# Overlap of the attention start-up and of the layer tail: Exp table preload, Q copies, first score maximum, input-transpose copies and final MoE evacuation

A Trainium2 kernel in raw Bass, reviewed for correctness before it was run.

## The reference

~~~python
import math
import jax, jax.numpy as jnp
from jax import lax
import numpy as np
D_MODEL = 1024
BATCH = 1
SEQ = 256
DEPTH = 2
N_HEADS = 16
N_KV_HEADS = 4
HEAD_DIM = D_MODEL // N_HEADS
KV_GROUP = N_HEADS // N_KV_HEADS
QKV_DIM = (N_HEADS + 2 * N_KV_HEADS) * HEAD_DIM
SCALE = HEAD_DIM ** -0.5
GRID_W = 64
ROPE_THETA = 10000.0
ROPE_AXIS_DIM = HEAD_DIM // 2
Q_BLOCK = 128
WINDOW = 128
N_MIXERS = 2
N_REL_BUCKETS = 32
REL_MAX_DIST = 128
N_GROUPS = 4
EXPERTS_PER_GROUP = 4
N_EXPERTS = N_GROUPS * EXPERTS_PER_GROUP
TOP_K_IN_GROUP = 2
D_EXPERT = D_MODEL // 2
NORM_EPS = 1e-6
NEG_INF = -1e30
kernel_name = 'hybrid_axial_window_gqa_hier_moe_encoder'
def rmsnorm(x, g):
    xf = x.astype(jnp.float32)
    y = xf * lax.rsqrt(jnp.mean(xf * xf, axis=-1, keepdims=True) + NORM_EPS)
    return (y * g.astype(jnp.float32)).astype(x.dtype)
def rope_tables(pos):
    half = ROPE_AXIS_DIM // 2
    freqs = ROPE_THETA ** (-(jnp.arange(half, dtype=jnp.float32) * 2.0 / ROPE_AXIS_DIM))
    ang = pos.astype(jnp.float32)[:, None] * freqs[None, :]
    return jnp.cos(ang), jnp.sin(ang)
def apply_rope_1d(x, cos, sin):
    half = x.shape[-1] // 2
    xf = x.astype(jnp.float32)
    x1, x2 = xf[..., :half], xf[..., half:]
    c = cos[None, :, None, :]
    s = sin[None, :, None, :]
    return jnp.concatenate([x1 * c - x2 * s, x2 * c + x1 * s], axis=-1).astype(x.dtype)
def apply_axial_rope(x, row_cs, col_cs):
    xr = apply_rope_1d(x[..., :ROPE_AXIS_DIM], *row_cs)
    xc = apply_rope_1d(x[..., ROPE_AXIS_DIM:], *col_cs)
    return jnp.concatenate([xr, xc], axis=-1)
def t5_bucket(rel):
    nb = N_REL_BUCKETS // 2
    max_exact = nb // 2
    ret = jnp.where(rel > 0, nb, 0)
    n = jnp.abs(rel)
    large = max_exact + (jnp.log(jnp.maximum(n, 1).astype(jnp.float32) / max_exact)
                         / math.log(REL_MAX_DIST / max_exact) * (nb - max_exact)).astype(jnp.int32)
    large = jnp.minimum(large, nb - 1)
    return ret + jnp.where(n < max_exact, n, large)
def global_attention(q, k, v):
    B, S = q.shape[0], q.shape[1]
    nb = S // Q_BLOCK
    qb = q.reshape(B, nb, Q_BLOCK, N_KV_HEADS, KV_GROUP, HEAD_DIM).transpose(1, 0, 2, 3, 4, 5)
    def block(qblk):
        s = jnp.einsum('bqhgd,bkhd->bhgqk', qblk, k, preferred_element_type=jnp.float32) * SCALE
        p = jax.nn.softmax(s, axis=-1)
        return jnp.einsum('bhgqk,bkhd->bqhgd', p.astype(v.dtype), v)
    o = lax.map(block, qb)
    return o.transpose(1, 0, 2, 3, 4, 5).reshape(B, S, N_HEADS * HEAD_DIM)
def _band(t, nb):
    tb = t.reshape(nb, Q_BLOCK, N_KV_HEADS, HEAD_DIM)
    tp = jnp.pad(tb, ((1, 1), (0, 0), (0, 0), (0, 0)))
    return jnp.concatenate([tp[:-2], tp[1:-1], tp[2:]], axis=1)
def window_attention(q, k, v, rel_bias, sink):
    B, S = q.shape[0], q.shape[1]
    nb = S // Q_BLOCK
    rel = jnp.arange(3 * Q_BLOCK)[None, :] - Q_BLOCK - jnp.arange(Q_BLOCK)[:, None]
    bias = rel_bias.astype(jnp.float32)[:, t5_bucket(rel)]
    bias = bias.reshape(N_KV_HEADS, KV_GROUP, Q_BLOCK, 3 * Q_BLOCK)
    key_pos = jnp.arange(nb)[:, None] * Q_BLOCK + jnp.arange(3 * Q_BLOCK)[None, :] - Q_BLOCK
    valid = (jnp.abs(rel) <= WINDOW)[None] & ((key_pos >= 0) & (key_pos < S))[:, None, :]
    sink_f = sink.astype(jnp.float32).reshape(1, N_KV_HEADS, KV_GROUP, 1, 1)
    def one_seq(args):
        qs, ks, vs = args
        qb = qs.reshape(nb, Q_BLOCK, N_KV_HEADS, KV_GROUP, HEAD_DIM)
        kb, vb = _band(ks, nb), _band(vs, nb)
        s = jnp.einsum('nqhgd,nkhd->nhgqk', qb, kb, preferred_element_type=jnp.float32) * SCALE
        s = jnp.where(valid[:, None, None], s + bias[None], NEG_INF)
        sink_col = jnp.broadcast_to(sink_f, s.shape[:-1] + (1,))
        p = jax.nn.softmax(jnp.concatenate([s, sink_col], axis=-1), axis=-1)[..., :-1]
        o = jnp.einsum('nhgqk,nkhd->nqhgd', p.astype(vs.dtype), vb)
        return o.reshape(S, N_HEADS * HEAD_DIM)
    return lax.map(one_seq, (q, k, v))
def hier_moe(x, w_group, w_expert, w1, w3, w2):
    B, S, D = x.shape
    t = x.reshape(B * S, D)
    g_prob = jax.nn.softmax(jnp.einsum('td,dg->tg', t, w_group, preferred_element_type=jnp.float32), axis=-1)
    g_top, g_idx = lax.top_k(g_prob, 1)
    e_logits = jnp.einsum('td,de->te', t, w_expert, preferred_element_type=jnp.float32)
    e_logits = e_logits.reshape(-1, N_GROUPS, EXPERTS_PER_GROUP)
    e_in = jnp.einsum('tge,tg->te', e_logits, jax.nn.one_hot(g_idx[:, 0], N_GROUPS, dtype=jnp.float32))
    e_top, e_idx = lax.top_k(e_in, TOP_K_IN_GROUP)
    e_w = jax.nn.softmax(e_top, axis=-1) * g_top
    expert_id = g_idx * EXPERTS_PER_GROUP + e_idx
    combine = jnp.einsum('tk,tke->te', e_w, jax.nn.one_hot(expert_id, N_EXPERTS, dtype=jnp.float32)).astype(t.dtype)
    y = jnp.zeros_like(t)
    for e in range(N_EXPERTS):
        h = jax.nn.silu(t @ w1[e]) * (t @ w3[e])
        y = y + combine[:, e:e + 1] * (h @ w2[e])
    return y.reshape(B, S, D)
def setup_inputs(seed: int = 0) -> dict:
    key = jax.random.key(seed)
    ks = jax.random.split(key, 16)
    f32 = jnp.float32
    nrm = lambda k, shape, scale: jax.random.normal(k, shape, f32) * scale
    return {
        'x': nrm(ks[0], (BATCH, SEQ, D_MODEL), 1.0),
        'ln_mix': 1.0 + nrm(ks[1], (DEPTH, D_MODEL), 0.02),
        'w_qkv': nrm(ks[2], (DEPTH, D_MODEL, QKV_DIM), D_MODEL ** -0.5),
        'q_norm': 1.0 + nrm(ks[3], (DEPTH, HEAD_DIM), 0.02),
        'k_norm': 1.0 + nrm(ks[4], (DEPTH, HEAD_DIM), 0.02),
        'w_o': nrm(ks[5], (DEPTH, N_HEADS * HEAD_DIM, D_MODEL), (N_HEADS * HEAD_DIM) ** -0.5),
        'rel_bias': nrm(ks[6], (N_HEADS, N_REL_BUCKETS), 0.5),
        'sinks': nrm(ks[7], (DEPTH // N_MIXERS, N_HEADS), 0.5),
        'ln_ffn': 1.0 + nrm(ks[8], (DEPTH, D_MODEL), 0.02),
        'w_group': nrm(ks[9], (DEPTH, D_MODEL, N_GROUPS), D_MODEL ** -0.5),
        'w_expert': nrm(ks[10], (DEPTH, D_MODEL, N_EXPERTS), D_MODEL ** -0.5),
        'w1': nrm(ks[11], (DEPTH, N_EXPERTS, D_MODEL, D_EXPERT), D_MODEL ** -0.5),
        'w3': nrm(ks[12], (DEPTH, N_EXPERTS, D_MODEL, D_EXPERT), D_MODEL ** -0.5),
        'w2': nrm(ks[13], (DEPTH, N_EXPERTS, D_EXPERT, D_MODEL), D_EXPERT ** -0.5),
    }
def reference(x, ln_mix, w_qkv, q_norm, k_norm, w_o, rel_bias, sinks, ln_ffn, w_group, w_expert, w1, w3, w2):
    B, S, _ = x.shape
    rows_n = S // GRID_W
    rows = jnp.repeat(jnp.arange(rows_n), GRID_W)
    cols = jnp.tile(jnp.arange(GRID_W), rows_n)
    row_cs = rope_tables(rows)
    col_cs = rope_tables(cols)
    nq = N_HEADS * HEAD_DIM
    nk = N_KV_HEADS * HEAD_DIM
    for i in range(DEPTH):
        h = rmsnorm(x, ln_mix[i])
        qkv = h @ w_qkv[i]
        q = rmsnorm(qkv[..., :nq].reshape(B, S, N_HEADS, HEAD_DIM), q_norm[i])
        k = rmsnorm(qkv[..., nq:nq + nk].reshape(B, S, N_KV_HEADS, HEAD_DIM), k_norm[i])
        v = qkv[..., nq + nk:].reshape(B, S, N_KV_HEADS, HEAD_DIM)
        if i % N_MIXERS == 0:
            q = apply_axial_rope(q, row_cs, col_cs)
            k = apply_axial_rope(k, row_cs, col_cs)
            o = global_attention(q, k, v)
        else:
            o = window_attention(q, k, v, rel_bias, sinks[i // N_MIXERS])
        x = x + o @ w_o[i]
        x = x + hier_moe(rmsnorm(x, ln_ffn[i]), w_group[i], w_expert[i], w1[i], w3[i], w2[i])
    return x
_drawn_inputs = setup_inputs
def setup_inputs(seed=0):
    import zlib
    import numpy as np
    out = dict(_drawn_inputs(seed))
    spreads = {}
    factors = {'ln_mix': 8.0, 'q_norm': 3.485, 'k_norm': 8.0, 'sinks': 8.0}
    for name, (base, spread) in spreads.items():
        noise = np.random.default_rng([zlib.crc32(name.encode()), seed]).standard_normal(out[name].shape)
        drawn = base * np.exp(spread * noise) if base else spread * noise
        out[name] = __import__('jax').numpy.asarray(drawn.astype(out[name].dtype))
    for name, factor in factors.items():
        out[name] = (out[name] * factor).astype(out[name].dtype)
    return out
~~~

## The kernel before

This version passed the check below.

Parts that the change does not touch are left out, as marked.

~~~python
from contextlib import ExitStack
import concourse.bass as bass
import numpy as np
from concourse import mybir
F32 = mybir.dt.float32
I32 = mybir.dt.int32
ALU = mybir.AluOpType
ACT = mybir.ActivationFunctionType
AX = mybir.AxisListType.X
P = 128
D = 1024
SEQ = 256
TT = SEQ // P
KB = D // P
DEPTH = 2
HEADS, KV_HEADS, HD = 16, 4, 64
NQ, NKV = HEADS * HD, KV_HEADS * HD
QKV = NQ + 2 * NKV
SCALE = HD ** -0.5
EPS = 1e-6
NEG = -1e30
WINDOW = 128
BUCKETS = 32
GROUPS, PER_GROUP = 4, 4
EXPERTS = GROUPS * PER_GROUP
DE = 512
FB = DE // P
PAIRS = EXPERTS // 2
SLOTS = 64
ROUNDS = SEQ // SLOTS
UNIT = 4096
LOGITS = GROUPS + EXPERTS
REL = 2 * SEQ
STEPS = 2 * TT
SLICES = 2 * STEPS
DUOS = 2 * SLICES
# ... lines 37 to 60 left out
def encoder(nc, x, ln_mix, w_qkv, q_norm, k_norm, w_o, rel_bias, sinks, ln_ffn, w_group, w_expert,
            w1, w3, w2, table, spread, out):
    with ExitStack() as ctx:
        def sb(name, shape, dt=F32):
            return ctx.enter_context(nc.sbuf_tensor(name, shape, dt))
        def sem(name):
            return ctx.enter_context(nc.semaphore(name))
        x_sb = sb("x_sb", [P, TT, D])
        ring = sb("ring", [P, 6, UNIT])
        attw = sb("attw", [P, 5, UNIT])
        work = sb("work", [P, UNIT])
        TABLE = table.shape[1]
        consts = sb("consts", [P, TABLE])
        ones = sb("ones", [P, P])
        ropet = sb("ropet", [P, 2, 2, TT, HD])
        wr = sb("wr", [P, KB, LOGITS])
        gqk = sb("gqk", [P, DEPTH, 2, HD])
        gains = sb("gains", [P, 2 * DEPTH, KB])
        sink = sb("sink", [P, HEADS])
        stat = sb("stat", [P, 70])
        posm = sb("posm", [P, TT, EXPERTS])
        comb = sb("comb", [P, TT, EXPERTS])
        flag = sb("flag", [P, DEPTH], I32)
        ps = ctx.enter_context(nc.psum_tensor("ps", [P, 8, 512], F32))
        bias_dram = nc.dram_tensor("bias_rows", (HEADS, REL), F32, kind="Internal").ap()
        o = 0
        ident, o = consts[:, o:o + P], o + P
        flip, o = consts[:, o:o + P], o + P
        before, o = consts[:, o:o + P], o + P
        slot_no, o = consts[:, o:o + SLOTS], o + SLOTS
        group_no, o = consts[:, o:o + EXPERTS], o + EXPERTS
        rope_raw = consts[:, o:TABLE].rearrange("p (w t a s) -> p w t a s", w=2, t=TT, a=2)
        def ring_w13(which, e):
            return ring[:, 2 * which + e, :].rearrange("p (k f) -> p k f", k=KB)
        def ring_w2(e):
            return ring[:, 4 + e, :].rearrange("p (k f) -> p k f", k=FB)
        wqkv = [attw[:, u, :].rearrange("p (k f) -> p k f", k=KB) for u in range(3)]
# ... lines 98 to 106 left out
        pT = [attw[:, 0, o:o + 1024].rearrange("p (c t q) -> p c t q", c=2, t=TT) for o in (2048, 1024)]
        qT = attw[:, 1, 0:2048].rearrange("p (a t j q) -> p a t j q", a=2, t=TT, j=4)
        prob = attw[:, 1, 2048:4096].rearrange("p (b h k) -> p b h k", b=4, h=2)
        xT = work[:, 0:2048].rearrange("p (k t) -> p k t", k=KB)
# ... lines 111 to 128 left out
        top_at = work[:, 3840:3840 + 8 * 2 * TT].bitcast(mybir.dt.uint32)
        ssq, ms, root, rstd = stat[:, 0:2], stat[:, 2:4], stat[:, 4:6], stat[:, 6:8]
        ms_r2 = stat[:, 8:10]
        hs, hm, hr, hrq = (stat[:, 10 + 8 * n:18 + 8 * n] for n in range(4))
        mx, nb, sm, sd, se, rc, rs = (stat[:, 42 + 4 * n:46 + 4 * n].rearrange("p (b h) -> p b h", b=2) for n in range(7))
        x_landed = [sem(f"x_landed{tt}") for tt in range(TT)]
        table_landed, small_landed = sem("table_landed"), sem("small_landed")
# ... lines 136 to 138 left out
        wo_landed = sem("wo_landed")
        even_landed = [sem(f"even_landed{u}") for u in range(5)]
        odd_landed = [sem(f"odd_landed{u}") for u in range(5)]
        last_landed = sem("last_landed")
        bias_written, out_written = sem("bias_written"), sem("out_written")
        bias_landed = [sem(f"bias_landed{b}") for b in range(4)]
        consts_set, gains_turned, gains_ready = sem("consts_set"), sem("gains_turned"), sem("gains_ready")
        bias_made, bias_copied, rope_ready = sem("bias_made"), sem("bias_copied"), sem("rope_ready")
        squared, ms_ready, root_ready, rstd_ready = sem("squared"), sem("ms_ready"), sem("root_ready"), sem("rstd_ready")
        xt_done, xt_copied = sem("xt_done"), sem("xt_copied")
        qkv_done, sq_done, hms_ready, hroot_ready = sem("qkv_done"), sem("sq_done"), sem("hms_ready"), sem("hroot_ready")
        qkn_ready, turned, turn_copied = sem("qkn_ready"), sem("turned"), sem("turn_copied")
        scored, max_ready, exp_done, p_ready = sem("scored"), sem("max_ready"), sem("exp_done"), sem("p_ready")
        pt_done, pt_copied, pv_done, o_copied = sem("pt_done"), sem("pt_copied"), sem("pv_done"), sem("o_copied")
        wo_done, attn_added = sem("wo_done"), sem("attn_added")
        logits_done, exp_in, exp_out, sel_ready = sem("logits_done"), sem("exp_in"), sem("exp_out"), sem("sel_ready")
        pos_done, routed, flag_ready = sem("pos_done"), sem("routed"), sem("flag_ready")
        moe_out_dve, moe_out_act = sem("moe_out_dve"), sem("moe_out_act")
        dve_step, act_step = sem("dve_step"), sem("act_step")
        class MoeSems:
            def __init__(self, tag, credit):
                self.pg_built = sem(tag + "pg_built")
                self.pc_built = sem(tag + "pc_built")
                self.gathered = sem(tag + "gathered")
                self.xg_copied = sem(tag + "xg_copied")
                self.pc_turned = sem(tag + "pc_turned")
                self.pct_copied = sem(tag + "pct_copied")
                self.w1_used = sem(tag + "w1_used")
                self.w3_used = sem(tag + "w3_used")
                self.silu_done = sem(tag + "silu_done")
                self.h_ready = sem(tag + "h_ready")
                self.ht_done = sem(tag + "ht_done")
                self.ht_copied = sem(tag + "ht_copied")
                self.w2_used = sem(tag + "w2_used")
                self.y0_copied = sem(tag + "y0_copied")
                self.y1_copied = sem(tag + "y1_copied")
                self.scattered = sem(tag + "scattered")
                self.credit = credit
        main = MoeSems("m_", 0)
        extra = [MoeSems(f"x{L}_", 1) for L in range(DEPTH)]
        extra_landed = [sem(f"extra_landed{L}") for L in range(DEPTH)]
        SMALL = 16 * 5
# ... lines 181 to 188 left out
        def _(sp):
# ... lines 190 to 212 left out
            def load_over(L, i, load_pair, mine, others, done, others_done):
                n = PAIRS * L + i + 1
                sp.wait_ge(main.w1_used, n)
                load_pair(L, i + 2, (0,))
                sp.wait_ge(others[4], others_done)
                load_pair(L, i + 2, (1,))
                sp.wait_ge(main.w3_used, n)
                load_pair(L, i + 2, (2,))
                sp.wait_ge(mine[1], done)
                load_pair(L, i + 2, (3,))
                sp.wait_ge(main.w2_used, 2 * n)
                load_pair(L, i + 2, (4,))
            xv = x.rearrange("b (t p) d -> p (b t) d", p=P)
# ... lines 226 to 238 left out
            for L in range(DEPTH):
# ... lines 240 to 250 left out
                if L + 1 < DEPTH:
                    sp.wait_ge(main.w1_used, n)
                    load_wqkv(L + 1, 0)
                    load_wqkv(L + 1, 1)
                    sp.wait_ge(main.w3_used, n)
                    load_wqkv(L + 1, 2)
                    load_wo(L + 1, 0)
                    sp.wait_ge(main.w2_used, 2 * n)
                    load_wo(L + 1, 1)
                with sp.If(more_rounds(sp, L)):
                    with sp.Fori(0, ROUNDS - 1) as r:
                        with sp.Fori(0, PAIRS) as i:
                            sp.wait_ge(extra[L].w2_used, r * (2 * PAIRS) + 2 * i + 1)
                            for u in range(6):
                                load_unit(L, i, u, extra_landed[L])
                    sp.wait_ge(extra[L].scattered, (ROUNDS - 1) * PAIRS)
                if L + 1 < DEPTH:
                    load_even(L + 1, 0, range(5))
# ... lines 269 to 278 left out
        def _(pool):
# ... lines 280 to 282 left out
            for L in range(DEPTH):
                for w, g in enumerate((q_norm, k_norm)):
                    pool.dma_start(gqk[:, L, w, :], g[L:L + 1, :].broadcast_to([P, HD])).then_inc(small_landed, 16)
            pool.dma_start(sink[:, :], sinks.broadcast_to([P, HEADS])).then_inc(small_landed, 16)
# ... lines 287 to 291 left out
            pool.wait_ge(qkn_ready, 6 * (DEPTH - 1))
            for u in range(DUOS):
                s, b = divmod(u, 4)
                tt, a = divmod(s, 2)
                c, jj = b % 2, b // 2
                h = 8 * a + 4 * c + 2 * jj
                if u >= 4:
                    pool.wait_ge(max_ready, DUOS + u - 3)
                start = h * REL + P - P * tt
                tile = bass.AP(tensor=bias_dram.tensor, offset=start, ap=[[1, P], [REL, 2], [1, SEQ]])
                pool.dma_start(bias_sb[b], tile).then_inc(bias_landed[b], 16)
        @block.scalar
        def _(act):
# ... lines 305 to 323 left out
            for L in range(DEPTH):
                square_x(2 * L)
                if L == 0:
                    act.wait_ge(bias_made, 1)
                    act.copy(bias_rows, ps[0:HEADS, 3, 0:REL]).then_inc(bias_copied, 1)
                for g in range(6):
                    nh = KV_HEADS if g < 2 else 8
                    act.wait_ge(qkv_done, 6 * L + g + 1)
                    if g == 0:
                        act.wait_ge(rstd_ready, 2 * L + 1)
                    if L == 0 and g == 0:
                        act.wait_ge(bias_written, 16)
                    if 6 * L + g:
                        act.wait_ge(hms_ready, 6 * L + g)
                    act.activation(sq[:, 0:nh * HD], ps[:, g, 0:nh * HD], ACT.Square).then_inc(sq_done, 1)
                    act.wait_ge(hms_ready, 6 * L + g + 1)
                    act.activation(hr[:, 0:nh], hm[:, 0:nh], ACT.Sqrt).then_inc(hroot_ready, 1)
                    if g == 3:
                        act.wait_ge(turned, 5 * L + 1)
                        act.copy(kT.rearrange("p a t -> p (a t)"), ps[:, 6, :]).then_inc(turn_copied, 1)
                    if g == 4:
                        act.wait_ge(turned, 5 * L + 2)
                        act.copy(qT[:, 0, 0].rearrange("p j q -> p (j q)"), ps[:, 7, :]).then_inc(turn_copied, 1)
                for n, (a, tt) in enumerate(((0, 1), (1, 0), (1, 1))):
                    act.wait_ge(turned, 5 * L + 3 + n)
                    act.copy(qT[:, a, tt].rearrange("p j q -> p (j q)"), ps[:, 6 + n % 2, :]).then_inc(turn_copied, 1)
                def copy_probs(u):
                    v, c = divmod(u, 2)
                    act.wait_ge(pt_done, DUOS * L + u + 1)
                    if v >= 2:
                        act.wait_ge(pv_done, SLICES * L + v - 1)
                    act.copy(pT[v % 2][:, c],
                             ps[:, 4 + u % 2, :].rearrange("p (t q) -> p t q", t=TT)).then_inc(pt_copied, 1)
                for u in range(DUOS):
                    act.wait_ge(max_ready, DUOS * L + u + 1)
                    if u >= 4:
                        act.wait_ge(pt_done, DUOS * L + u - 3)
                    for h in range(2):
                        src, scale = (ps[:, u % 4, 256 * h:256 * h + 256], SCALE) if L == 0 else (prob[:, u % 4, h, :], 1.0)
                        last = act.activation(prob[:, u % 4, h, :], src, ACT.Exp, bias=nb[:, u % 2, h:h + 1],
                                              scale=scale, accum_out=sm[:, u % 2, h:h + 1])
                    if L == 1:
                        last = act.activation(se[:, u % 2, :], sd[:, u % 2, :], ACT.Exp)
                    last.then_inc(exp_done, 1)
                    if u >= 2:
                        copy_probs(u - 2)
                copy_probs(DUOS - 2)
                copy_probs(DUOS - 1)
                square_x(2 * L + 1)
                for n in range(2):
                    act.wait_ge(exp_in, 2 * L + n + 1)
                    if n == 0:
                        act.activation(rt[8][:, 0:TT * GROUPS], rt[8][:, 0:TT * GROUPS], ACT.Exp).then_inc(exp_out, 1)
                    else:
                        act.activation(rt[9][:, 0:TT], rt[9][:, 0:TT], ACT.Exp).then_inc(exp_out, 1)
                def moe_pair(m, R, i, load_last=False):
                    n = PAIRS * R + i
                    act.wait_ge(m.w1_used, n + 1)
                    act.activation(h_sb, ps[:, 6, :], ACT.Silu).then_inc(m.silu_done, 1)
                    act.wait_ge(m.ht_done, n + 1)
                    act.copy(hT.rearrange("p k s -> p (k s)"), ps[:, 6, :]).then_inc(m.ht_copied, 1)
                    act.wait_ge(m.pc_turned, n + 1)
                    act.copy(pcT.rearrange("p t c -> p (t c)"), ps[:, 5, 0:TT * P]).then_inc(m.pct_copied, 1)
                    act.wait_ge(m.w2_used, 2 * n + 2 + m.credit)
                    if load_last:
                        act.dma_start(ring_w2(1), w2v[L, 2 * i + 3]).then_inc(last_landed, 16)
                    act.copy(y_sb[:, 512:1024], ps[:, 5, :]).then_inc(m.y1_copied, 1)
                with act.Fori(0, PAIRS - 1) as i:
                    moe_pair(main, L, i, load_last=True)
                moe_pair(main, L, PAIRS - 1)
                with act.If(more_rounds(act, L)):
                    with act.Fori(0, ROUNDS - 1) as r:
                        with act.Fori(0, PAIRS) as i:
                            moe_pair(extra[L], r, i)
                    act.wait_ge(extra[L].scattered, (ROUNDS - 1) * PAIRS)
                act.wait_ge(main.scattered, PAIRS * (L + 1))
                for half in range(2):
                    act.copy(x_sb[:, 1, 512 * half:512 * half + 512], ps[:, 2 + half, :]).then_inc(moe_out_act, 1)
        @block.vector
        def _(dve):
# ... lines 404 to 431 left out
            def inverse_rms(n):
                dve.wait_ge(root_ready, n + 1)
                dve.reciprocal(rstd, root).then_inc(rstd_ready, 1)
                dve.wait_ge(rstd_ready, n + 1)
            def copy_xt(n, only=None):
                for tt in range(TT) if only is None else [only]:
                    for kh in range(2):
                        dve.wait_ge(xt_done, 4 * n + 2 * tt + kh + 1)
                        g = gains[:, n // 2 + DEPTH * (n % 2), 4 * kh:4 * kh + 4].unsqueeze(2).broadcast_to([P, 4, P])
                        dve.tensor_tensor(xT[:, 4 * kh:4 * kh + 4, P * tt:P * tt + P],
                                          ps[:, 4 + 2 * tt + kh, :].rearrange("p (k q) -> p k q", k=4), g,
                                          ALU.mult).then_inc(xt_copied, 1)
            def head_norm(L, g):
                tt, part = g % 2, g // 2
                nh = KV_HEADS if part == 0 else 8
                w = nh * HD
                dve.wait_ge(sq_done, 6 * L + g + 1)
                step(dve.tensor_reduce(hs[:, 0:nh], sq[:, 0:w].rearrange("p (h d) -> p h d", h=nh), AX, ALU.add))
                dve.tensor_scalar(hm[:, 0:nh], hs[:, 0:nh], ms_r2[:, tt:tt + 1], EPS, ALU.mult, ALU.add).then_inc(hms_ready, 1)
                dve.wait_ge(hroot_ready, 6 * L + g + 1)
                step(dve.reciprocal(hrq[:, 0:nh], hr[:, 0:nh]))
                step(dve.tensor_scalar(hs[:, 0:nh], hrq[:, 0:nh], rstd[:, tt:tt + 1], None, ALU.mult))
                heads = lambda ap: ap[:, 0:w].rearrange("p (h d) -> p h d", h=nh)
                step(dve.tensor_tensor(heads(t0), heads(ps[:, g, :]), hs[:, 0:nh].unsqueeze(2).broadcast_to([P, nh, HD]), ALU.mult))
                if part == 0:
                    dve.wait_ge(qkv_done, 6 * L + 2)
                    dve.tensor_scalar(vv[:, tt, :], ps[:, g, 256:512], rstd[:, tt:tt + 1], None, ALU.mult)
                    dst = kn[:, tt, :].rearrange("p (h d) -> p h d", h=nh)
                    shaped = lambda ap: ap[:, 0:w].rearrange("p (h d) -> p h d", h=nh)
                else:
                    slot = 2 * (part - 1) + tt
                    if slot >= 2:
                        dve.wait_ge(turned, 5 * L + slot)
                    dst = qn[:, slot % 2, :].rearrange("p (j c d) -> p c j d", j=4, c=2)
                    shaped = lambda ap: ap[:, 0:w].rearrange("p (c j d) -> p c j d", j=4, c=2)
                which = 0 if part else 1
                if L == 0:
                    C, S = ropet[:, which, 0, tt, :], ropet[:, which, 1, tt, :]
                    step(dve.tensor_tensor(heads(t1), heads(t0), C.unsqueeze(1).broadcast_to([P, nh, HD]), ALU.mult))
                    split = lambda ap: ap[:, 0:w].rearrange("p (h a f s) -> p h a f s", h=nh, a=2, f=2)
                    Sf = S.rearrange("p (a f s) -> p a f s", a=2, f=2)
                    for f in range(2):
# ... lines 474 to 478 left out
                else:
# ... lines 480 to 485 left out
                    ins.then_inc(qkn_ready, 1)
            def duo_max(L, u):
                bank = ps[:, u % 4, :].rearrange("p (h k) -> p h k", h=2)
                dve.wait_ge(scored, DUOS * L + u + 1)
                if L == 0:
                    step(dve.tensor_reduce(mx[:, u % 2, :], bank, AX, ALU.max))
                    dve.tensor_scalar(nb[:, u % 2, :], mx[:, u % 2, :], -SCALE, None, ALU.mult).then_inc(max_ready, 1)
                    return
                s, b = divmod(u, 4)
                h0 = 8 * (s % 2) + 4 * (b % 2) + 2 * (b // 2)
                dve.wait_ge(bias_landed[b], 16 * (s + 1))
                if u >= 4:
                    dve.wait_ge(pt_done, DUOS * L + u - 3)
                for h in range(2):
                    ins = dve.tensor_tensor_reduce(prob[:, b, h, :], bank[:, h, :], bias_sb[b][:, h, :], SCALE,
# ... lines 501 to 503 left out
                dve.tensor_scalar(nb[:, u % 2, :], mx[:, u % 2, :], -1.0, None, ALU.mult).then_inc(max_ready, 1)
            def duo_scale(L, u):
                dve.wait_ge(exp_done, DUOS * L + u + 1)
                total = sm[:, u % 2, :]
                if L == 1:
# ... lines 509 to 513 left out
                ins.then_inc(p_ready, 1)
                dve.wait_ge(p_ready, DUOS * L + u + 1)
            def copy_o(L, s):
                tt, a = divmod(s, 2)
                dve.wait_ge(pv_done, SLICES * L + 2 * s + 2)
                dve.tensor_copy(oT[:, 4 * a:4 * a + 4, P * tt:P * tt + P],
                                ps[:, 6 + s % 2, :].rearrange("p (j q) -> p j q", j=4)).then_inc(o_copied, 1)
            E = EXPERTS
# ... lines 522 to 561 left out
            def place(L):
# ... lines 563 to 565 left out
                step(dve.tensor_scalar(posm[:, :, 0:E], posm[:, :, 0:E], -1.0, None, ALU.add))
                build_gather(main, 0)
                step(dve.tensor_reduce(oh_sum, ps[:, 7, 2 * E:4 * E].rearrange("p (t w) -> p w t", t=TT), AX, ALU.add))
                step(dve.tensor_reduce(sum_g[:, 0:1], oh_sum, AX, ALU.max))
# ... lines 570 to 595 left out
            def copy_gathered(L, m, n, half):
                dve.wait_ge(m.gathered, 2 * n + half + 1)
                g = gains[:, L + DEPTH, 4 * half:4 * half + 4].unsqueeze(2).broadcast_to([P, 4, P])
                dve.tensor_tensor(xg[:, 4 * half:4 * half + 4, :], ps[:, 7 - half, :].rearrange("p (k s) -> p k s", k=4), g,
                                  ALU.mult).then_inc(m.xg_copied, 1)
            def moe_pair(L, m, R, i, last=False):
                n = PAIRS * R + i
                if not last:
                    dve.wait_ge(m.gathered, 2 * n + 2)
                    build_gather(m, i + 1)
                build_combine(m, i)
                dve.wait_ge(m.silu_done, n + 1)
                dve.wait_ge(m.w3_used, n + 1)
                dve.tensor_tensor(h_sb, h_sb, ps[:, 7, :], ALU.mult).then_inc(m.h_ready, 1)
                if not last:
                    copy_gathered(L, m, n + 1, 0)
                dve.wait_ge(m.w2_used, 2 * n + 1 + m.credit)
                dve.tensor_copy(y_sb[:, 0:512], ps[:, 4, :]).then_inc(m.y0_copied, 1)
                if not last:
                    copy_gathered(L, m, n + 1, 1)
            def moe_round(L, m, R):
                for half in range(2):
                    copy_gathered(L, m, PAIRS * R, half)
                with dve.Fori(0, PAIRS - 1) as i:
                    moe_pair(L, m, R, i)
                moe_pair(L, m, R, PAIRS - 1, last=True)
            for L in range(DEPTH):
                mean_square(2 * L)
                copy_xt(2 * L)
                inverse_rms(2 * L)
                step(dve.scalar_tensor_tensor(ms_r2, rstd, 1.0 / HD, rstd, ALU.mult, ALU.mult))
                if L == 0:
                    make_rotary_tables()
                for g in range(6):
                    head_norm(L, g)
                for u in range(DUOS):
                    duo_max(L, u)
                    if u:
                        duo_scale(L, u - 1)
                    if u >= 8 and u % 4 == 0:
                        copy_o(L, u // 4 - 2)
                duo_scale(L, DUOS - 1)
                copy_o(L, STEPS - 2)
                copy_o(L, STEPS - 1)
                for n in range(4):
                    tt, half = divmod(n, 2)
                    dve.wait_ge(wo_done, 4 * L + n + 1)
                    xs = x_sb[:, tt, 512 * half:512 * half + 512]
                    dve.tensor_tensor(xs, xs, ps[:, n, :], ALU.add).then_inc(attn_added, 1)
                    if n == 3:
                        copy_xt(2 * L + 1, 0)
                mean_square(2 * L + 1)
                copy_xt(2 * L + 1, 1)
                choose(L)
                inverse_rms(2 * L + 1)
                weigh_choice_in(L)
                place(L)
                weigh_choice(L)
                moe_round(L, main, L)
                dve.wait_ge(main.scattered, PAIRS * (L + 1))
                with dve.If(more_rounds(dve, L)):
                    m = extra[L]
                    with dve.Fori(0, ROUNDS - 1) as r:
                        dve.tensor_scalar(posm[:, :, :], posm[:, :, :], -float(SLOTS), None, ALU.add).then_inc(m.pg_built, 1)
                        dve.wait_ge(m.pg_built, (PAIRS + 1) * r + 1)
                        build_gather(m, 0)
                        moe_round(L, m, r)
                        dve.wait_ge(m.scattered, PAIRS * r + PAIRS)
                for half in range(2):
                    dve.tensor_copy(x_sb[:, 0, 512 * half:512 * half + 512], ps[:, half, :]).then_inc(moe_out_dve, 1)
        @block.tensor
        def _(pe):
            def turn_x(n, only=None):
                for tt in range(TT) if only is None else [only]:
                    if n == 0:
                        pe.wait_ge(x_landed[tt], 16)
                    elif n % 2:
                        pe.wait_ge(attn_added, 4 * (n // 2) + 2 * tt + 2)
                    elif tt == 0:
                        pe.wait_ge(moe_out_dve, n)
                    else:
                        pe.wait_ge(moe_out_act, n)
                    for kh in range(2):
                        for k in range(4):
                            c = (4 * kh + k) * P
                            last = pe.transpose(ps[:, 4 + 2 * tt + kh, P * k:P * k + P], x_sb[:, tt, c:c + P], ident)
# ... lines 682 to 687 left out
            for L in range(DEPTH):
                order = ident if L == 0 else flip
                turn_x(2 * L)
                if L == 0:
                    pe.wait_ge(gains_ready, 2)
                    pe.wait_ge(consts_set, 1)
                    pe.wait_ge(spread_landed, 16)
                    pe.matmul(ps[0:HEADS, 3, 0:REL], rel_t, spread_sb, start=True, stop=True).then_inc(bias_made, 1)
                for g in range(6):
                    part, tt = divmod(g, 2)
                    pe.wait_ge(xt_copied, 8 * L + 2 * tt + 2)
                    if g in (4, 5):
                        pe.wait_ge(xt_copied, 8 * L + 4)
                    if L == 0 and g == 3:
                        pe.wait_ge(bias_copied, 1)
                    if part:
                        pe.wait_ge(wq_landed[part - 1], 16 * (L + 1))
                    for k in range(KB):
                        if part == 0 and k % 4 == 0:
                            pe.wait_ge(wkv_landed[k // 4], 16 * (L + 1))
                        last = pe.matmul(ps[:, g, :], xT[:, k, P * tt:P * tt + P], wqkv[part][:, k, :],
                                         start=(k == 0), stop=(k == KB - 1))
                    last.then_inc(qkv_done, 1)
                    if g == 3:
                        pe.wait_ge(xt_copied, 8 * L + 4)
                        pe.wait_ge(qkn_ready, 6 * L + 2)
                        for a in range(2):
                            for t in range(TT):
                                last = pe.transpose(ps[:, 6, 256 * a + P * t:256 * a + P * t + P],
                                                    kn[:, t, P * a:P * a + P], ident)
                        last.then_inc(turned, 1)
                    if g == 4:
                        pe.wait_ge(qkn_ready, 6 * L + 3)
                        for j in range(4):
                            last = pe.transpose(ps[:, 7, P * j:P * j + P], qn[:, 0, P * j:P * j + P], order)
                        last.then_inc(turned, 1)
                def turn_q(n):
                    pe.wait_ge(qkn_ready, 6 * L + 3 + n)
                    pe.wait_ge(turn_copied, 5 * L + n)
                    for j in range(4):
                        last = pe.transpose(ps[:, 7 - n % 2, P * j:P * j + P], qn[:, n % 2, P * j:P * j + P], order)
                    last.then_inc(turned, 1)
                def scores(v):
                    tt, a, jj = v // 4, v // 2 % 2, v % 2
                    if v < 2:
                        pe.wait_ge(turn_copied, 5 * L + 2)
                        pe.wait_ge(qkn_ready, 6 * L + 2 + 2 * v)
                    else:
                        pe.wait_ge(exp_done if L == 0 else max_ready, DUOS * L + 2 * v - 2)
                    if v == 2:
                        pe.wait_ge(turn_copied, 5 * L + 5)
                    for h in range(2):
                        for c in range(2):
                            last = pe.matmul(ps[:, 2 * jj + c, 256 * h:256 * h + 256],
                                             qT[HD * c:HD * c + HD, a, tt, 2 * jj + h, :],
                                             kT[HD * c:HD * c + HD, a, :], start=True, stop=True,
                                             tile_position=(HD * c, 0))
                            if h:
                                last.then_inc(scored, 1)
                def turn_probs(u):
                    pe.wait_ge(p_ready, DUOS * L + u + 1)
                    if u >= 2:
                        pe.wait_ge(pt_copied, DUOS * L + u - 1)
                    for t in range(TT):
                        for h in range(2):
# ... lines 753 to 755 left out
                def weigh(v):
                    s, jj = divmod(v, 2)
                    a = s % 2
                    pe.wait_ge(pt_copied, DUOS * L + 2 * v + 2)
                    if s >= 2:
                        pe.wait_ge(o_copied, STEPS * L + s - 1)
# ... lines 762 to 768 left out
                def project(n):
                    tt, half = divmod(n, 2)
                    for b in range(KB):
                        last = pe.matmul(ps[:, n, :], oT[:, b, P * tt:P * tt + P], wo[:, b, 512 * half:512 * half + 512],
# ... lines 773 to 786 left out
                pe.wait_ge(wo_landed, 64 * (L + 1))
                pe.wait_ge(exp_done if L == 0 else max_ready, DUOS * (L + 1))
                pe.wait_ge(o_copied, STEPS * L + 2)
                project(0)
# ... lines 791 to 798 left out
                def seed(tt):
                    for half in range(2):
                        pe.matmul(ps[:, 2 * tt + half, :], ident, x_sb[:, tt, 512 * half:512 * half + 512], start=True, stop=True)
                seed(0)
                pe.wait_ge(wr_landed, 32 * (L + 1))
# ... lines 804 to 807 left out
                                         start=(k == 0), stop=(k == KB - 1))
                last.then_inc(logits_done, 1)
                seed(1)
                pe.wait_ge(sel_ready, L + 1)
                sel = rt[7][:, 0:TT * EXPERTS].rearrange("p (t w) -> p t w", t=TT)
                E = EXPERTS
                sel_row = sel.rearrange("p t w -> p (t w)")
                pe.matmul(ps[:, 7, 0:2 * E], before, sel_row, start=True, stop=False)
                pe.matmul(ps[:, 7, E:2 * E], ones[:, :], sel[:, 0, :], start=False, stop=True)
                pe.matmul(ps[:, 7, 2 * E:4 * E], ones[:, :], sel_row, start=True, stop=True).then_inc(pos_done, 1)
                def gather(m, half):
                    for k in range(4):
                        c = (4 * half + k) * P
                        for tt in range(TT):
                            last = pe.matmul(ps[:, 7 - half, P * k:P * k + P], x_sb[:, tt, c:c + P],
                                             pg[:, tt].rearrange("p e s -> p (e s)"), start=(tt == 0), stop=(tt == TT - 1))
                    last.then_inc(m.gathered, 1)
                def scatter(m, n):
                    pe.wait_ge(m.y0_copied, n)
                    pe.wait_ge(m.y1_copied, n)
                    for tt in range(TT):
                        for half in range(2):
                            last = pe.matmul(ps[:, 2 * tt + half, :], pcT[:, tt, :], y_sb[:, 512 * half:512 * half + 512],
                                             start=False, stop=False, skip_group_check=True)
                    last.then_inc(m.scattered, 1)
                def moe_pair(m, R, i, built, landed, w13=ring_w13, w2=ring_w2, first=False, last_pair=False):
                    n = PAIRS * R + i
                    pe.wait_ge(m.xg_copied, 2 * n + 2)
                    for which, used in ((0, m.w1_used), (1, m.w3_used)):
                        landed(2 * which)
                        landed(2 * which + 1)
                        for k in range(KB):
                            for e in range(2):
                                last = pe.matmul(ps[SLOTS * e:SLOTS * e + SLOTS, 6 + which, :],
                                                 xg[:, k, SLOTS * e:SLOTS * e + SLOTS], w13(which, e)[:, k, :],
                                                 start=(k == 0), stop=(k == KB - 1), tile_position=(0, SLOTS * e))
                        last.then_inc(used, 1)
                    if not first:
                        scatter(m, n)
                    pe.wait_ge(m.h_ready, n + 1)
                    for k in range(FB):
                        last = pe.transpose(ps[:, 6, P * k:P * k + P], h_sb[:, P * k:P * k + P], ident)
# ... lines 850 to 860 left out
                    for half in range(2):
# ... lines 862 to 868 left out
                        if half == 0:
                            if not last_pair:
                                gather(m, 1)
                            pe.wait_ge(m.pct_copied, n + 1)
                pe.wait_ge(main.pg_built, PAIRS * L + 1)
                pe.wait_ge(flag_ready, L + 1)
                gather(main, 0)
                gather(main, 1)
                b0 = PAIRS * L
                def even_has(i, half_i):
                    return lambda u: pe.wait_ge(*((even_landed[u], 16 * half_i + 16 * (PAIRS // 2 * L + 1)) if u < 5 else
                                                  (last_landed, 16 * i + 16 * (b0 + 1))))
                def odd_has(i, half_i):
                    return lambda u: pe.wait_ge(*((odd_landed[u], 16 * half_i + 16 * (PAIRS // 2 * L + 1)) if u < 5 else
                                                  (last_landed, 16 * i + 16 * (b0 + 1))))
                moe_pair(main, L, 0, b0 + 1, even_has(0, 0), first=True)
                with pe.Fori(0, PAIRS // 2 - 1) as j:
                    moe_pair(main, L, 2 * j + 1, 2 * j + (b0 + 2), odd_has(2 * j + 1, j), odd_w13, odd_w2)
                    moe_pair(main, L, 2 * j + 2, 2 * j + (b0 + 3), even_has(2 * j + 2, j + 1))
                moe_pair(main, L, PAIRS - 1, b0 + PAIRS, odd_has(PAIRS - 1, PAIRS // 2 - 1), odd_w13, odd_w2, last_pair=True)
                scatter(main, PAIRS * (L + 1))
                with pe.If(more_rounds(pe, L)):
                    m = extra[L]
                    pe.transpose(ps[:, 7, 0:P], ident, ident).then_inc(m.w2_used, 1)
                    with pe.Fori(0, ROUNDS - 1) as r:
                        has = lambda i: (lambda u: pe.wait_ge(extra_landed[L], 96 * PAIRS * r + 96 * i + 96))
                        b0 = (PAIRS + 1) * r + 1
                        pe.wait_ge(m.pg_built, b0 + 1)
                        gather(m, 0)
                        gather(m, 1)
                        moe_pair(m, r, 0, b0 + 1, has(0), first=True)
                        with pe.Fori(1, PAIRS - 1) as i:
                            moe_pair(m, r, i, b0 + i + 1, has(i))
                        moe_pair(m, r, PAIRS - 1, b0 + PAIRS, has(PAIRS - 1), last_pair=True)
                        scatter(m, PAIRS * r + PAIRS)
_INS = ["x", "ln_mix", "w_qkv", "q_norm", "k_norm", "w_o", "rel_bias", "sinks", "ln_ffn", "w_group", "w_expert",
        "w1", "w3", "w2"]
def kernel(**inputs):
    import concourse.bacc as _bacc
    from concourse.bass_utils import run_bass_kernel_spmd as _run
    nc = _bacc.Bacc("TRN2", target_bir_lowering=False, num_devices=1)
    arrays, args = {}, []
    table, spread = shape_constants()
    for name, a in [(n, np.ascontiguousarray(inputs[n])) for n in _INS] + [("table", table), ("spread", spread)]:
        arrays[f"in_{name}_dram"] = a
        args.append(nc.dram_tensor(f"in_{name}_dram", a.shape, mybir.dt.from_np(a.dtype), kind="ExternalInput").ap())
    out = nc.dram_tensor("out_dram", (1, SEQ, D), F32, kind="ExternalOutput").ap()
# ... lines 916 to 919 left out
~~~

## The change

The change shortens the serial stretches at three engine hand-offs. ScalarE touches Exp on a spare `stat` column before the scores arrive, so the table switch is off the critical path, and the last Q copy moves behind the first exponential. VectorE takes the first score maximum inside the last head normalisation and copies the first transposed x tile before waiting for the mean square. At the end of a layer VectorE evacuates token tile 0 once its own final scatter is complete, signalled by `tile_summed`, without waiting for tile 1.

~~~diff
--- before.py
+++ after.py
@@ -76,9 +76,9 @@
         wr = sb("wr", [P, KB, LOGITS])
         gqk = sb("gqk", [P, DEPTH, 2, HD])
         gains = sb("gains", [P, 2 * DEPTH, KB])
         sink = sb("sink", [P, HEADS])
-        stat = sb("stat", [P, 70])
+        stat = sb("stat", [P, 71])
         posm = sb("posm", [P, TT, EXPERTS])
         comb = sb("comb", [P, TT, EXPERTS])
         flag = sb("flag", [P, DEPTH], I32)
         ps = ctx.enter_context(nc.psum_tensor("ps", [P, 8, 512], F32))
@@ -152,8 +152,9 @@
         pt_done, pt_copied, pv_done, o_copied = sem("pt_done"), sem("pt_copied"), sem("pv_done"), sem("o_copied")
         wo_done, attn_added = sem("wo_done"), sem("attn_added")
         logits_done, exp_in, exp_out, sel_ready = sem("logits_done"), sem("exp_in"), sem("exp_out"), sem("sel_ready")
         pos_done, routed, flag_ready = sem("pos_done"), sem("routed"), sem("flag_ready")
+        tile_summed = sem("tile_summed")
         moe_out_dve, moe_out_act = sem("moe_out_dve"), sem("moe_out_act")
         dve_step, act_step = sem("dve_step"), sem("act_step")
         class MoeSems:
             def __init__(self, tag, credit):
@@ -343,11 +344,15 @@
                         act.copy(kT.rearrange("p a t -> p (a t)"), ps[:, 6, :]).then_inc(turn_copied, 1)
                     if g == 4:
                         act.wait_ge(turned, 5 * L + 2)
                         act.copy(qT[:, 0, 0].rearrange("p j q -> p (j q)"), ps[:, 7, :]).then_inc(turn_copied, 1)
-                for n, (a, tt) in enumerate(((0, 1), (1, 0), (1, 1))):
-                    act.wait_ge(turned, 5 * L + 3 + n)
-                    act.copy(qT[:, a, tt].rearrange("p j q -> p (j q)"), ps[:, 6 + n % 2, :]).then_inc(turn_copied, 1)
+                act.activation(stat[:, 70:71], stat[:, 70:71], ACT.Exp, scale=0.0)
+                def copy_q(n):
+                    a, tt = divmod(n, 2)
+                    act.wait_ge(turned, 5 * L + 2 + n)
+                    act.copy(qT[:, a, tt].rearrange("p j q -> p (j q)"), ps[:, 7 - n % 2, :]).then_inc(turn_copied, 1)
+                copy_q(1)
+                copy_q(2)
                 def copy_probs(u):
                     v, c = divmod(u, 2)
                     act.wait_ge(pt_done, DUOS * L + u + 1)
                     if v >= 2:
@@ -364,8 +369,10 @@
                                               scale=scale, accum_out=sm[:, u % 2, h:h + 1])
                     if L == 1:
                         last = act.activation(se[:, u % 2, :], sd[:, u % 2, :], ACT.Exp)
                     last.then_inc(exp_done, 1)
+                    if u == 0:
+                        copy_q(3)
                     if u >= 2:
                         copy_probs(u - 2)
                 copy_probs(DUOS - 2)
                 copy_probs(DUOS - 1)
@@ -452,8 +459,10 @@
                 step(dve.reciprocal(hrq[:, 0:nh], hr[:, 0:nh]))
                 step(dve.tensor_scalar(hs[:, 0:nh], hrq[:, 0:nh], rstd[:, tt:tt + 1], None, ALU.mult))
                 heads = lambda ap: ap[:, 0:w].rearrange("p (h d) -> p h d", h=nh)
                 step(dve.tensor_tensor(heads(t0), heads(ps[:, g, :]), hs[:, 0:nh].unsqueeze(2).broadcast_to([P, nh, HD]), ALU.mult))
+                if g == 5:
+                    duo_max(L, 0)
                 if part == 0:
                     dve.wait_ge(qkv_done, 6 * L + 2)
                     dve.tensor_scalar(vv[:, tt, :], ps[:, g, 256:512], rstd[:, tt:tt + 1], None, ALU.mult)
                     dst = kn[:, tt, :].rearrange("p (h d) -> p h d", h=nh)
@@ -619,20 +628,20 @@
                 with dve.Fori(0, PAIRS - 1) as i:
                     moe_pair(L, m, R, i)
                 moe_pair(L, m, R, PAIRS - 1, last=True)
             for L in range(DEPTH):
+                copy_xt(2 * L, 0)
                 mean_square(2 * L)
-                copy_xt(2 * L)
+                copy_xt(2 * L, 1)
                 inverse_rms(2 * L)
                 step(dve.scalar_tensor_tensor(ms_r2, rstd, 1.0 / HD, rstd, ALU.mult, ALU.mult))
                 if L == 0:
                     make_rotary_tables()
                 for g in range(6):
                     head_norm(L, g)
-                for u in range(DUOS):
+                for u in range(1, DUOS):
                     duo_max(L, u)
-                    if u:
-                        duo_scale(L, u - 1)
+                    duo_scale(L, u - 1)
                     if u >= 8 and u % 4 == 0:
                         copy_o(L, u // 4 - 2)
                 duo_scale(L, DUOS - 1)
                 copy_o(L, STEPS - 2)
@@ -651,17 +660,18 @@
                 weigh_choice_in(L)
                 place(L)
                 weigh_choice(L)
                 moe_round(L, main, L)
-                dve.wait_ge(main.scattered, PAIRS * (L + 1))
                 with dve.If(more_rounds(dve, L)):
                     m = extra[L]
+                    dve.wait_ge(main.scattered, PAIRS * (L + 1))
                     with dve.Fori(0, ROUNDS - 1) as r:
                         dve.tensor_scalar(posm[:, :, :], posm[:, :, :], -float(SLOTS), None, ALU.add).then_inc(m.pg_built, 1)
                         dve.wait_ge(m.pg_built, (PAIRS + 1) * r + 1)
                         build_gather(m, 0)
                         moe_round(L, m, r)
                         dve.wait_ge(m.scattered, PAIRS * r + PAIRS)
+                dve.wait_ge(tile_summed, L + 1)
                 for half in range(2):
                     dve.tensor_copy(x_sb[:, 0, 512 * half:512 * half + 512], ps[:, half, :]).then_inc(moe_out_dve, 1)
         @block.tensor
         def _(pe):
@@ -821,15 +831,17 @@
                         for tt in range(TT):
                             last = pe.matmul(ps[:, 7 - half, P * k:P * k + P], x_sb[:, tt, c:c + P],
                                              pg[:, tt].rearrange("p e s -> p (e s)"), start=(tt == 0), stop=(tt == TT - 1))
                     last.then_inc(m.gathered, 1)
-                def scatter(m, n):
+                def scatter(m, n, final=False):
                     pe.wait_ge(m.y0_copied, n)
                     pe.wait_ge(m.y1_copied, n)
                     for tt in range(TT):
                         for half in range(2):
                             last = pe.matmul(ps[:, 2 * tt + half, :], pcT[:, tt, :], y_sb[:, 512 * half:512 * half + 512],
                                              start=False, stop=False, skip_group_check=True)
+                        if final and tt == 0:
+                            last.then_inc(tile_summed, 1)
                     last.then_inc(m.scattered, 1)
                 def moe_pair(m, R, i, built, landed, w13=ring_w13, w2=ring_w2, first=False, last_pair=False):
                     n = PAIRS * R + i
                     pe.wait_ge(m.xg_copied, 2 * n + 2)
@@ -885,9 +897,9 @@
                 with pe.Fori(0, PAIRS // 2 - 1) as j:
                     moe_pair(main, L, 2 * j + 1, 2 * j + (b0 + 2), odd_has(2 * j + 1, j), odd_w13, odd_w2)
                     moe_pair(main, L, 2 * j + 2, 2 * j + (b0 + 3), even_has(2 * j + 2, j + 1))
                 moe_pair(main, L, PAIRS - 1, b0 + PAIRS, odd_has(PAIRS - 1, PAIRS // 2 - 1), odd_w13, odd_w2, last_pair=True)
-                scatter(main, PAIRS * (L + 1))
+                scatter(main, PAIRS * (L + 1), final=True)
                 with pe.If(more_rounds(pe, L)):
                     m = extra[L]
                     pe.transpose(ps[:, 7, 0:P], ident, ident).then_inc(m.w2_used, 1)
                     with pe.Fori(0, ROUNDS - 1) as r:
~~~

## The check

The check is the build for the chip, then a run in the instruction-level simulator with its race detector on. The run must end, and the outputs must be finite and agree with the reference within bounds. The ways it can end:

A. it passes
B. a data race: two accesses to the same memory (SBUF, PSUM or DRAM) that nothing orders, a PSUM bank conflict among them
C. a semaphore race: a wait that different increments can meet, or an increment or clear that is not ordered with a wait and can change what the wait sees
D. deadlock or hang: instructions wait on each other for ever, whether the build finds the cycle, the simulator stops, or the run times out
E. NaN or inf turns up in an output or on the way
F. wrong values: finite, but they differ from the reference by more than the check allows
G. a read of memory that was never written or still holds another tile's data, or an access out of bounds
H. the build refuses the kernel: no space, an operand or instruction that the hardware rules do not allow, or a check of the builder such as low-precision accumulation
I. the chip stops the program with an error

## The review, before the run

**Exp preload (least trusted).** The new line is `act.activation(stat[:, 70:71], stat[:, 70:71], ACT.Exp, scale=0.0)`.
- Column 70 exists only because `stat` grew from 70 to 71. The named views end at 42 + 4·7 = 70, so none of them covers it.
- The diff adds no memset or other write to it. Only a whole-`stat` memset in an omitted line could initialise it, and nothing visible needs one: `hs`, `hm`, `mx` and `nb` are written before use, and `sm` is reused without being cleared.
- In layer 0 the operand is therefore unwritten SBUF, which the simulator holds as NaN. `scale=0.0` does not clean it, because 0·NaN + bias is NaN.
- The Trainium skill's "ScalarE: Activation LUTs" says scale and bias are applied first and that exp maps NaN to NaN. The instruction reads NaN and writes NaN on all 128 partitions.
- Nobody consumes the column, so the final output stays clean. A finite check on intermediates would stop here; a check on outputs alone would not.

**Q copies.** Old n=0,1,2 used banks 6,7,6 and `turned` 5L+3..5. `copy_q(1..3)` gives banks 6,7,6 and the same thresholds and destinations.
- `turn_copied` still totals 5 per layer.
- `turn_q(3)` needs 5L+3, which `copy_q(1)` supplies before ACT blocks on `max_ready`.
- `scores(2)` waits for 5L+5, so it follows `copy_q(3)`.
- `weigh(0)` reuses bank 6 only after `pt_copied`, which follows `copy_q(3)` in ACT order.

**duo_max(L, 0) inside head_norm(5).** It waits for `scored` 16L+1 before qkn 6L+6 exists.
- PE must therefore issue `scores(0)` before `turn_q(3)`, which waits for `qkn_ready` 6L+6. That order is in omitted lines.
- `scores(0)` needs only `turn_copied` 5L+2 and qkn 6L+2, and `scores(1)` only 6L+4. Those thresholds make sense only for early scores, so deadlock is unlikely.
- `prob` overlays `wqkv[1]`, but `scored` follows every QKV matmul on PE.
- `t0` is finished by `step` before the inserted call. `nb[:, 0]` is rewritten by `duo_max(2)`, still after `duo_scale(0)`.
- In layer 1 the bias tile for u=0 is issued after `qkn_ready` 6, so its wait can be met.

**copy_xt order.** `xt_copied` still rises tile 0 then tile 1, so 8L+2 and 8L+4 hold.
- The xT overwrite in layer 1 waits for `xt_done` 9. PE reaches that after the whole final scatter, so its reads of `pcT` and `y_sb` are over.
- The FFN path already copied tile 0 before `mean_square`, so the square scratch should not alias xT.
- In layer 0, `gains` must already be ordered by the hidden DVE preamble. That is a small race risk.

**Layer tail.** `tile_summed` rises once per layer, after both tt=0 matmuls, and is awaited as 1 then 2.
- DVE then reads banks 0 and 1 while PE writes banks 2 and 3. The Trainium skill's "PSUM — Partial Sum Buffer" places the conflict within a bank and quadrant, so these are disjoint.
- Gathers reading `x_sb` tile 0 precede the final scatter on PE.
- When extra rounds run, DVE waits for `main.scattered` inside the `If` and for `m.scattered` each round.
- ACT keeps its full `main.scattered` wait before banks 2 and 3.

**Space and numerics.** One extra fp32 column costs 4 bytes per partition. The visible SBUF total is about 212,100 of roughly 212,992 bytes. The arithmetic on real data is unchanged.

The semaphore and bank work closes, apart from the hidden PE order and the `gains` order. The read of `stat[:, 70:71]` is closed by no visible line.

Chances: A 0.36, B 0.05, C 0.01, D 0.05, E 0.38, F 0.02, G 0.11, H 0.01, I 0.01.

Forecast: E

## The result

The version read memory that it had not written, or went out of bounds.

~~~text
RuntimeError: Attempt to read data for sbuf tensor stat (id: 17) accessed memory that's uninitialized
~~~

## The repair

A later version passed the same check. Against the failing version:

~~~diff
--- before.py
+++ after.py
@@ -339,19 +339,20 @@
                     act.activation(sq[:, 0:nh * HD], ps[:, g, 0:nh * HD], ACT.Square).then_inc(sq_done, 1)
                     act.wait_ge(hms_ready, 6 * L + g + 1)
                     act.activation(hr[:, 0:nh], hm[:, 0:nh], ACT.Sqrt).then_inc(hroot_ready, 1)
                     if g == 3:
                         act.wait_ge(turned, 5 * L + 1)
                         act.copy(kT.rearrange("p a t -> p (a t)"), ps[:, 6, :]).then_inc(turn_copied, 1)
                     if g == 4:
                         act.wait_ge(turned, 5 * L + 2)
                         act.copy(qT[:, 0, 0].rearrange("p j q -> p (j q)"), ps[:, 7, :]).then_inc(turn_copied, 1)
-                act.activation(stat[:, 70:71], stat[:, 70:71], ACT.Exp, scale=0.0)
+                act.wait_ge(consts_set, 1)
+                act.activation(stat[:, 70:71], ones[:, 0:1], ACT.Exp)
                 def copy_q(n):
                     a, tt = divmod(n, 2)
                     act.wait_ge(turned, 5 * L + 2 + n)
                     act.copy(qT[:, a, tt].rearrange("p j q -> p (j q)"), ps[:, 7 - n % 2, :]).then_inc(turn_copied, 1)
                 copy_q(1)
                 copy_q(2)
                 def copy_probs(u):
                     v, c = divmod(u, 2)
                     act.wait_ge(pt_done, DUOS * L + u + 1)
~~~

## Why

**The fault.** The change widens `stat` with `stat = sb("stat", [P, 71])` and adds, in the ScalarE loop over layers, `act.activation(stat[:, 70:71], stat[:, 70:71], ACT.Exp, scale=0.0)`. The instruction is there for its function, not for its value: it makes Exp run ahead of the softmax. It still has an input operand, and that operand is column 70.

No line shown writes column 70 before this read. The named views of `stat` are `ssq` to `rstd` in columns 0 to 7, `ms_r2` in 8 and 9, and four groups of eight starting at 10, which end at 42. Then come seven groups of four starting at 42, and 42 + 4·7 = 70. Their last column is 69. Column 70 came into being with the change, and the only instruction shown that touches it is the one that reads it.

**Order of events.** In the trip L = 0, ScalarE finishes the six head groups and reaches the new line. It fetches one fp32 per partition from column 70. Those bytes were never written, so the simulator stops with "Attempt to read data for sbuf tensor stat (id: 17) accessed memory that's uninitialized". In the trip L = 1 the column would have held the result of the first trip, so only the first trip reads unwritten memory.

`scale=0.0` gives no protection. It is arithmetic applied to a value that has already been read, and the message objects to the read.

**The repair.** The line that removes the fault is `act.activation(stat[:, 70:71], ones[:, 0:1], ACT.Exp)`. The input is now a column of `ones`, a constant the kernel already holds and which TensorE uses as a matmul operand. Column 70 is only an output, and no line shown reads it. Exp is still issued at the same place, so the early table switch is kept.

The other new line, `act.wait_ge(consts_set, 1)`, orders ScalarE's read behind the writer of the constants. That writer is in lines left out. In the trip L = 0 ScalarE has already waited on `bias_made`, and TensorE raises `bias_made` only after its own `pe.wait_ge(consts_set, 1)`. The order therefore already seems to exist through that chain, and the new wait states it directly. Whether the repair would pass without this wait was not run.

Dropping `scale=0.0` belongs to the new input. A unit scale on a known finite value is harmless.

This is a cure and not a silencing, because the unwritten read is gone. A memset of column 70 in the preamble, ordered before the preload, should remove the unwritten read as well (not run).

**What is not involved.** The repair shown changes only these lines, and the repaired version passed the whole check, race detector included. The reordered `copy_q` calls, `duo_max(L, 0)` inside `head_norm`, the split `copy_xt` and `tile_summed` stand as they were.

**What is not settled.** The message names the tensor but neither the column nor the instruction. The column map and the one-hunk repair point to this line together. Whether the version would have ended correctly had the read been let through was not run.

## On a chip

Probably only the checker objects: on the chip the read would return whatever the column held, the result could be NaN if that was NaN or infinite, and it goes back to column 70, which no line shown reads except the preload itself. This rests on the kernel's code and, for the scale being applied before the function and exp returning NaN for NaN, on the Trainium skill's "ScalarE: Activation LUTs"; no chip run is shown.

## The review in hindsight

The review named the cause and chose another letter. It picked the preload as least trusted, counted the views of `stat` to 70, and wrote that "In layer 0 the operand is therefore unwritten SBUF". That is already a read of memory that was never written, case G, yet G received 0.11 against 0.38 for E and 0.36 for A.

The step that went wrong was: "The instruction reads NaN and writes NaN on all 128 partitions", followed by "A finite check on intermediates would stop here; a check on outputs alone would not." It assumed, without checking, that the read would be let through and judged by the value it produced. What fails first is the access, before any value is formed. The operand `stat[:, 70:71]` in the input place, with no earlier writer in any line shown, pointed to G rather than E; the 0·NaN argument came one step too late.

The passages on `turn_copied`, `duo_max`, `xt_copied` and `tile_summed` found no fault, and the repaired version passed with all of those parts unchanged.

## What to carry to other kernels

When an instruction is added only for its side effect, such as a table preload or a warm-up, check its input operand as strictly as that of any other instruction: find the line that writes those bytes and what orders it before the read. For an activation on a float input, as here, multiplying by zero or discarding the result does not excuse an unwritten input, because the simulator stops at the read. When a scratch tensor is widened, map the named views to columns and look for the first writer of the new ones. An existing constant can serve as the input; check which line writes it and that a wait orders the read behind that write.
